# A change to a kernel

A Trainium2 kernel in Tile for eight cores. Each change is traced through the code before it is run; then its result is given, and at the end why.

## The inputs

From the reference program:

~~~python
D_MODEL = 1024
BATCH = 1
SEQ = 256
DEPTH = 2
HEAD_DIM = 64
ROPE_THETA = 10000.0
LN_EPS = 1e-5
A_HEADS = 8
IDX_HEADS = 8
IDX_DIM = 32
DSA_TOPK = 256
DSA_Q_BLOCK = 128
B_HEADS = 8
MOBA_BLOCK = 256
MOBA_TOPK = 3
MOBA_Q_CHUNK = 32
C_HEADS = 16
DILATED_CFG = ((128, 1), (512, 4), (2048, 16))
BAND_BLOCK = 128
D_FF = 2816
N_EXPERTS = 8
TOP_K = 2
D_FF_EXPERT = 3584
MOE_BLOCK = 256
DEEPNORM_ALPHA = (2 * DEPTH) ** 0.25
DEEPNORM_BETA = (8 * DEPTH) ** -0.25
N_EVEN = (DEPTH + 1) // 2
N_ODD = DEPTH // 2
EVEN_SPLITS = (A_HEADS * HEAD_DIM, HEAD_DIM, HEAD_DIM, IDX_HEADS * IDX_DIM, IDX_DIM, IDX_HEADS,
               B_HEADS * HEAD_DIM, B_HEADS * HEAD_DIM, B_HEADS * HEAD_DIM)
EVEN_IN = sum(EVEN_SPLITS)
EVEN_MIX = (A_HEADS + B_HEADS) * HEAD_DIM
ODD_MIX = C_HEADS * HEAD_DIM
ODD_IN = 3 * ODD_MIX
kernel_name = 'hybrid_dsa_moba_dilated_deepnorm_moe'
F32 = jnp.float32
_drawn_inputs = setup_float32
def setup_float32(seed: int = 0) -> dict:
    key = jax.random.key(0)
    ks = jax.random.split(key, 20)
    def nrm(k, shape, scale):
        return jax.random.normal(k, shape, F32) * scale
    beta = DEEPNORM_BETA
    hd = HEAD_DIM
    even_col = jnp.concatenate([
        jnp.ones((A_HEADS * hd + hd,), F32), jnp.full((hd,), beta, F32),
        jnp.ones((IDX_HEADS * IDX_DIM + IDX_DIM + IDX_HEADS + 2 * B_HEADS * hd,), F32),
        jnp.full((B_HEADS * hd,), beta, F32)])
    odd_col = jnp.concatenate([jnp.ones((2 * ODD_MIX,), F32), jnp.full((ODD_MIX,), beta, F32)])
    d = D_MODEL
    return {
        'x': nrm(ks[0], (BATCH, SEQ, d), 1.0),
        'even_w_in': nrm(ks[1], (N_EVEN, d, EVEN_IN), d ** -0.5) * even_col,
        'even_w_out': nrm(ks[2], (N_EVEN, EVEN_MIX, d), EVEN_MIX ** -0.5 * beta),
        'even_ln1_g': 1.0 + nrm(ks[3], (N_EVEN, d), 0.02),
        'even_ln1_b': nrm(ks[4], (N_EVEN, d), 0.02),
        'even_w1': nrm(ks[5], (N_EVEN, d, D_FF), d ** -0.5),
        'even_w3': nrm(ks[6], (N_EVEN, d, D_FF), d ** -0.5),
        'even_w2': nrm(ks[7], (N_EVEN, D_FF, d), D_FF ** -0.5 * beta),
        'even_ln2_g': 1.0 + nrm(ks[8], (N_EVEN, d), 0.02),
        'even_ln2_b': nrm(ks[9], (N_EVEN, d), 0.02),
        'odd_w_in': nrm(ks[10], (N_ODD, d, ODD_IN), d ** -0.5) * odd_col,
        'odd_w_out': nrm(ks[11], (N_ODD, ODD_MIX, d), ODD_MIX ** -0.5 * beta),
        'odd_ln1_g': 1.0 + nrm(ks[12], (N_ODD, d), 0.02),
        'odd_ln1_b': nrm(ks[13], (N_ODD, d), 0.02),
        'odd_router': nrm(ks[14], (N_ODD, d, N_EXPERTS), d ** -0.5),
        'odd_w1': nrm(ks[15], (N_ODD, N_EXPERTS, d, D_FF_EXPERT), d ** -0.5),
        'odd_w3': nrm(ks[16], (N_ODD, N_EXPERTS, d, D_FF_EXPERT), d ** -0.5),
        'odd_w2': nrm(ks[17], (N_ODD, N_EXPERTS, D_FF_EXPERT, d), D_FF_EXPERT ** -0.5 * beta),
        'odd_ln2_g': 1.0 + nrm(ks[18], (N_ODD, d), 0.02),
        'odd_ln2_b': nrm(ks[19], (N_ODD, d), 0.02),
    }
def setup_float32(seed=0):
    import zlib
    import numpy as np
    out = dict(_drawn_inputs(seed))
    spreads = {}
    factors = {}
    for name, (base, spread) in spreads.items():
        noise = np.random.default_rng([zlib.crc32(name.encode()), seed]).standard_normal(out[name].shape)
        drawn = base * np.exp(spread * noise) if base else spread * noise
        out[name] = __import__('jax').numpy.asarray(drawn.astype(out[name].dtype))
    for name, factor in factors.items():
        out[name] = (out[name] * factor).astype(out[name].dtype)
    return out
def setup_inputs():
    return {k: jnp.asarray(v).astype(jnp.bfloat16) for k, v in setup_float32(0).items()}
~~~

## The kernel

This version passes the check below. Parts that the changes do not touch are left out, as marked.

~~~python
import ml_dtypes
import numpy as np
import concourse.bass as bass
import concourse.tile as tile
from concourse import mybir
BF = mybir.dt.bfloat16
F32 = mybir.dt.float32
I32 = mybir.dt.int32
U32 = mybir.dt.uint32
ALU = mybir.AluOpType
AF = mybir.ActivationFunctionType
AX = mybir.AxisListType
# ... lines 13 to 17 left out
EPS = 1e-5
# ... lines 19 to 29 left out
def _rope(dim):
    inv = 10000.0 ** (-np.arange(0, dim, 2, dtype=np.float64) / dim)
    ang = np.arange(256, dtype=np.float64)[:, None] * inv[None, :]
    return np.cos(ang).T, np.sin(ang).T
def _consts():
    p = np.arange(128)
    t = np.arange(256)
    c, s = _rope(64)
    c64 = c[p % 32]
    s64 = np.where((p % 64 < 32)[:, None], -s[p % 32], s[p % 32])
# ... lines 40 to 46 stand in the diff
    mask = mk1[128:]
    own = np.zeros((8, 128, 512))
    j = np.arange(32)
    for k in range(8):
        tok = 128 * (j // 16) + 16 * k + j % 16
        for g in range(4):
            rows = slice(32 * g, 32 * g + 32)
            own[k, rows, 32 * g:32 * g + 32] = c32[rows][:, tok]
            own[k, rows, 128 + 32 * g:128 + 32 * g + 32] = s32[rows][:, tok]
        own[k, :32, 256:512] = t[None, :] > tok[:, None]
    bf = ml_dtypes.bfloat16
    return rope.astype(bf), mask.astype(np.float32), own.astype(bf)
def kernel(tc, ins, outs):
    nc = tc.nc
    pe, dve, act, pool_e, sp = nc.tensor, nc.vector, nc.scalar, nc.gpsimd, nc.sync
    out = outs[0]
    rope_tab, mask, own = _consts()
    d_blob2 = nc.inline_tensor(rope_tab, "c_rope")
# ... lines 65 to 68 left out
    with ExitStack() as es:
        es.enter_context(tc.manual_schedule(engines={mybir.EngineType.SP}))
        cst = es.enter_context(tc.sbuf_pool(name="cst", bufs=1))
        wk = es.enter_context(tc.sbuf_pool(name="wk", bufs=1))
        sl = es.enter_context(tc.sbuf_pool(name="sl", bufs=1))
        l0es = es.enter_context(ExitStack())
        l0 = l0es.enter_context(tc.sbuf_pool(name="l0", bufs=1))
# ... lines 76 to 79 left out
        def bank(dt=F32):
            return pscur[0].tile([128, 512 if dt == F32 else 1024], dt, name="ps", tag="ps")
        def slot(k, name):
            return sl.tile([128, 6144], BF, name=name, tag=f"s{k}")
        def gate(t, src, eng=None):
            if eng is act:
                act.copy(t[0:1, 0:1], src)
            else:
                (eng or pool_e).tensor_copy(t[0:1, 0:1], src)
        dum = cst.tile([128, 512], BF, name="dum")
        dve.memset(dum[:], 0.0)
        dps = [psd.tile([128, 512], F32, name="dps")]
        def warm(n, N=512, dst=None):
            for t in dst or [dps[0]] * n:
                tc.keep_in_program_order(pe.matmul(t[:, 0:N], dum[:, 0:128], dum[:, 0:N], start=True, stop=True))
        warm(5)
# ... lines 96 to 102 stand in the diff
        wo0 = l0.tile([128, 1024], BF, name="wo0")
        w2t = l0.tile([128, 3, 1024], BF, name="w2t")
        cm = l0.tile([128, 256], F32, name="cm")
        co = l0.tile([128, 256], BF, name="co")
        cau = l0.tile([32, 256], BF, name="cau")
        rtab = l0.tile([128, 1024], BF, name="rtab")
        offs = {}
        def const(nm, pool, shape=(128, 128), dt=BF):
            offs[nm] = pool.tile(list(shape), dt, name="k_" + nm)[:]
            return offs[nm]
        def match(out, pattern, op, cm=1):
            i = onesc if len(pattern) == 1 else onesc.rearrange("p (g j) -> p g j", g=pattern[0][1])
            pool_e.affine_select(out=out, in_=i, pattern=pattern, compare_op=op, fill=0.0, base=0, channel_multiplier=cm)
        onesc = const("ones", cst)
# ... lines 117 to 122 stand in the diff
        e32f = const("e32f", l0, (128, 32), F32)
        dve.tensor_reduce(e32f, ident.rearrange("p (g j) -> p j g", g=4), AX.X, ALU.add)
        e32 = const("e32", l0, (128, 32))
        dve.tensor_copy(e32, e32f)
        pm64 = const("pm64", l0)
        for q in range(2):
            pool_e.tensor_copy(pm64.rearrange("p (a b c) -> p a b c", b=2, c=32)[:, :, q, :], ident.rearrange("p (a b c) -> p a b c", b=2, c=32)[:, :, 1 - q, :])
        tri = const("tri", l0)
        match(tri, [[1, 128]], ALU.is_gt, -1)
        negi = const("negi", l0)
        pool_e.tensor_scalar(negi, ident, -BIG, None, ALU.mult)
        e4 = const("e4", l0)
# ... lines 135 to 143 stand in the diff
            pool_e.tensor_scalar(sel0.rearrange("p (a m) -> p a m", a=2)[:, a, 16 * a:16 * a + 16], e32[:, 0:16], 1.0, None, ALU.mult)
            pool_e.tensor_tensor(sel0.rearrange("p (a m) -> p a m", a=2)[:, a, 16 * a:16 * a + 16], sel0.rearrange("p (a m) -> p a m", a=2)[:, a, 16 * a:16 * a + 16], e32[:, 16:32], ALU.add)
        lt = const("lt", cst)
        pool_e.tensor_scalar(lt, ident, 0.5, None, ALU.mult)
        pool_e.tensor_tensor(lt, lt, tri, ALU.add)
        io = l0.tile([128, 256], I32, name="io")
        pool_e.iota(io[:], pattern=[[1, 256]], base=0, channel_multiplier=0)
        iota0 = const("iota0", cst, (128, 256))
        pool_e.tensor_scalar(iota0, io[:], -127.5, None, ALU.add)
        for j, nm in enumerate(("c32", "s32", "c64", "s64")):
            offs[nm] = rtab[:, 256 * j:256 * j + 256]
# ... lines 155 to 158 left out
        lng = cst.tile([128, 8, 256], BF, name="lng")
        xv = ins["x"][0].rearrange("(t p) d -> p t d", p=128)
        wi = ins["even_w_in"][0].rearrange("(j p) n -> p j n", p=128)
        down = d_own[bass.ds(pid, 1), :, :].rearrange("a p n -> (a p) n")
        act.dma_start(out=xt[:, 1, :], in_=xv[:, 1, :])
# ... lines 164 to 174 stand in the diff
        sp.dma_start(out=w0[:, :, 256:384], in_=wi[:, :, 512:640])
        w1v = ins["even_w1"][0].rearrange("(j p) n -> p j n", p=128)
        w3v = ins["even_w3"][0].rearrange("(j p) n -> p j n", p=128)
        sp.dma_start(out=w1t[:, :, 0:352], in_=w1v)
        sp.dma_start(out=w1t[:, :, 352:704], in_=w3v)
        lnv = wk.tile([4, 8, 256], BF, name="lnv", tag="lnvt")
        LN8 = [f"{nm}_{k}" for nm in ("even_ln1", "even_ln2", "odd_ln1", "odd_ln2") for k in ("g", "b")]
        for i, nm in enumerate(LN8):
            pool_e.dma_start(out=lnv[:, i, :], in_=ins[nm][0].rearrange("(g f) -> g f", g=4))
        for hh in range(2):
            sp.dma_start(out=wo0[64 * hh:64 * hh + 64, :], in_=ins["even_w_out"][0, bass.ds(pid * 64 + 512 * hh, 64), :])
        for j, (f0, fn) in enumerate(FT):
            sp.dma_start(out=w2t[0:fn, j, :], in_=ins["even_w2"][0, f0:f0 + fn, :])
        rt = cst.tile([128, 8, 8], BF, name="rt")
# ... lines 189 to 195 stand in the diff
        w2d = ins["odd_w2"][0, 0].rearrange("(c j p) n -> c p j n", p=128, j=2)
        frames = {}
        PARTS = ((0, 768), (768, 1024))
        def unit(u):
            k = u // 3
            if k not in frames:
# ... lines 202 to 208 stand in the diff
            a, b = PARTS[q]
            return m2(c)[:, 2 * a:2 * b].rearrange("p (j n) -> p j n", j=2)
        def m13(c, w):
            return unit(2 * c + w).rearrange("p (j n) -> p j n", j=8)
# ... lines 213 to 224 stand in the diff
        pinned = [False]
        def pin(inst):
            if pinned[0]:
                tc.keep_in_program_order(inst)
            return inst
        def evac(i, dst, src):
            return dve.tensor_copy(dst, src) if i % 2 == 0 else act.copy(dst, src)
        def collect(parts, n=0, g=None, between=None):
            with tc.collective(replica_groups=G8, shared_outs=[p[0][:] for p in parts], sems=len(parts)) as cc:
                incs = []
                for i, (dst, src, kw) in enumerate(parts):
                    if i and between is not None:
                        src = between()
                    incs.append(cc.remote_dma_broadcast_einops(dst[:], src, remote_sem=cc.sems[i], **kw))
                for i, (dst, src, kw) in enumerate(parts):
# ... lines 240 to 242 left out
        def rope(psq, cc, ss, pm, dst, t1eng=None, order=False):
# ... lines 244 to 257 left out
        class Chain:
# ... lines 259 to 267 left out
            def max_add(self, mk):
                self.src = w2x.tile([128, 256], F32, name=f"sm{self.nm}", tag=f"sm{self.nm}", bufs=1)[:, 0:self.W]
# ... lines 270 to 275 left out
            def exp(self):
                W = self.W
# ... lines 278 to 282 left out
            def norm(self, eng=None):
                W = self.W
# ... lines 285 to 288 left out
            def tr(self, e):
                b = bank(BF)
                W = self.W
# ... lines 292 to 300 left out
        UNITS = ((1, 0, 512), (1, 512, 512), (0, 0, 512), (0, 512, 256), (0, 768, 256))
        UNITS_H = (((0, 0, 512), (1, 0, 512), (0, 512, 256), (1, 512, 256)), ((0, 768, 256), (1, 768, 256)))
        def mix(snd, fn, steps=1):
            bs = {}
            order = [(u, st) for u in range(5) for st in range(steps)]
            if steps > 1:
                order = [(0, 0), (1, 0), (0, 1), (1, 1)] + order[2 * steps:]
            for u, st in order:
                if u not in bs:
                    bs[u] = bank()
                a, c0, w = UNITS[u]
# ... lines 312 to 322 left out
        def snd_tile(by_h=False, nm="snd"):
            if by_h:
                return [(mo, wk)[h].tile([128, 2, b - a], BF, name=f"{nm}m{h}", tag=f"{nm}{h}") for h, (a, b) in enumerate(PARTS)]
            return [wk.tile([128, 1024], BF, name=f"{nm}{h}", tag=f"{nm}{h}") for h in range(2)]
        def exchange(snd, n=0, by_h=False):
            rcv = snd_tile(by_h, "rcv")
            if by_h:
                parts = [(rcv[h], snd[h][:], dict(rearrange="R (S r) a f -> S (R r) a f", sizes={"r": 16})) for h in range(2)]
            else:
                parts = [(rcv[h], snd[h][:], dict(rearrange="R (S r) f -> S (R r) f", sizes={"r": 16})) for h in (1, 0)]
            collect(parts, n, None if by_h else (snd[0][0:1, 1023:1024], act))
            return rcv
        def split_res(res):
            hi = wk.tile([128, 256], BF, name="r_hi", tag="r_hi")
            lo = wk.tile([128, 256], BF, name="r_lo", tag="r_lo")
            act.activation(hi[:], res, AF.Copy, scale=ALPHA)
# ... lines 339 to 391 stand in the diff
            xf = wk.tile([128, 256], F32, name="xf", tag=f"xf{int(tag[1]) % 2}")
            return xf, xb, emit
        def gather_xT(xb, emit, n=0):
            ds = []
            parts = []
            for h in range(2):
                mine = wk.tile([128, 2, 4, 16], BF, name=f"mine{h}", tag=f"mine{h}")
                ev = l0.tile([128, 2, 8, 4, 16], BF, name=f"ev{h}", tag=f"u2{h}")
                emit(xb, 128 * h, 128 * h + 128)
                b = bank(BF)
                pe.transpose(b[:, 0:128], xb[:, h * 128:h * 128 + 128], ident)
                evac(1 - h, mine[:].rearrange("p a g r -> p g a r"), b[:, 0:128].rearrange("p (g a r) -> p g a r", g=4, a=2))
                parts.append((ev, mine[:], dict(repeat="R p a g r -> S p a R g r")))
                ds.append(ev)
            collect(parts, n, (mine[0:1, 1, 3, 15:16], dve))
            return [ds[kt % 2][:, :, :, kt // 2, :] for kt in range(8)]
        for t in range(2):
            for q in range(2):
                b = bank(BF)
                for j in range(4):
                    kt = 4 * q + j
                    pe.transpose(b[:, 128 * j:128 * j + 128], xt[:, t, kt * 128:kt * 128 + 128], ident)
                evac(q, xTh[q][:, :, 128 * t:128 * t + 128], b[:, 0:512].rearrange("p (k t) -> p k t", k=4))
        xTo2 = l0.tile([128, 8, 32], BF, name="xTo2")
# ... lines 416 to 422 stand in the diff
                for g in range(4):
                    tc.keep_in_program_order(pe.matmul(ikb[32 * g:32 * g + 32, 0:256], w0[:, kt, 640:672], xTh[kt // 4][:, kt % 4, :], start=kt == 0, stop=kt == 7,
                                                       tile_position=(0, 32 * g)))
        ikproj(range(4))
        for m in range(2):
            for kt in range(8):
                tc.keep_in_program_order(pe.matmul(iqb[:, 32 * m:32 * m + 32], w0[:, kt, 384 + 128 * m:512 + 128 * m], xTo2[:, kt, :], start=kt == 0, stop=kt == 7))
        iqs = l0.tile([128, 64], BF, name="iqs")
        act.copy(iqs[:], iqb[:, 0:64])
        ikproj(range(4, 8))
        tc.keep_in_program_order(pe.matmul(iqp[:, 0:64], pm32, iqs[:], start=True, stop=True))
        for kt in range(8):
            for g in range(4):
                pe.matmul(iwb[32 * g:32 * g + 32, 0:2], xTo2[:, kt, :], w0[:, kt, 672 + g:680:4], start=kt == 0, stop=kt == 7,
                          tile_position=(0, 32 * g))
# ... lines 438 to 451 left out
        dve.tensor_tensor(ikc[:], ikb[:, 0:256], offs["c32"], ALU.mult)
        iks = l0.tile([128, 256], BF, name="iks")
        dve.tensor_tensor(iks[:], pb[:, 0:256], offs["s32"], ALU.mult)
        scb = [bank(), bank()]
        for j, src in enumerate((ikc, iks)):
# ... lines 457 to 479 left out
        def proj0(cols):
            b = bank()
            for kt in range(8):
                if len(cols) == 1:
                    pe.matmul(b[:, 0:256], w0[:, kt, cols[0]:cols[0] + 128], xTh[kt // 4][:, kt % 4, :], start=kt == 0, stop=kt == 7)
                else:
                    for i, c in enumerate(cols):
                        pe.matmul(b[64 * i:64 * i + 64, 0:256], w0[:, kt, c:c + 64], xTh[kt // 4][:, kt % 4, :], start=kt == 0, stop=kt == 7, tile_position=(0, 64 * i))
            return b
        qT0 = l0.tile([128, 256], BF, name="qT0")
        kT0 = l0.tile([128, 256], BF, name="kT0")
        v0 = l0.tile([128, 2, 128], BF, name="v0")
        def rope_pool(b, dst):
            x1 = w2x.tile([128, 256], BF, name="rp_q")
            act.copy(x1[:], b[:, 0:256])
            pb = bank()
            pe.matmul(pb[:, 0:256], offs["pm64"], x1[:], start=True, stop=True)
            x2 = w2x.tile([128, 256], BF, name="rp_r")
            act.copy(x2[:], pb[:, 0:256])
            t1 = w2x.tile([128, 256], F32, name="rope_1", tag="rope_1")
            pool_e.tensor_tensor(t1[:], x1[:], offs["c64"], ALU.mult)
# ... lines 501 to 506 stand in the diff
        for t in range(2):
            for kt in range(8):
                pe.matmul(vb[:, 128 * t:128 * t + 128], xTh[kt // 4][:, kt % 4, 128 * t:128 * t + 128],
                          w0[:, kt, 192:448].rearrange("p (s n) -> p s n", s=2)[:, :, 0:64], start=kt == 0, stop=kt == 7)
        act.copy(v0[:].rearrange("p t n -> p (t n)"), vb[:, 0:256])
        so = l0.tile([128, 2, 32], BF, name="so")
        pool_e.memset(so[:], 0.0)
        for a in range(2):
            pool_e.tensor_copy(so[:, a, 16 * a:16 * a + 16], ident[:, bass.ds(pidp * 16, 16)])
        xob = bank()
        for a in range(2):
            for g in range(4):
                (tc.keep_in_program_order if a + g == 0 else (lambda i: i))(pe.matmul(xob[32 * g:32 * g + 32, 0:256], so[:, a, :], xt[:, a, 256 * g:256 * g + 256], start=a == 0, stop=a == 1, tile_position=(0, 32 * g)))
        warm(6)
        x_own = l0.tile([128, 256], BF, name="x_own")
        act.copy(x_own[:], xob[:, 0:256])
# ... lines 523 to 543 left out
        for k in range(3):
            sp.dma_start(out=wqkv[:, :, 128 * k:128 * k + 128], in_=wi1[:, :, bass.ds(pid * 128 + 1024 * k, 128)])
        sp.dma_start(out=wo1, in_=ins["odd_w_out"][0])
        stream(NW[1])
        oTs = [l0.tile([128, 128], BF, name=f"oTs{t}", tag=f"oTs{t}") for t in range(2)]
# ... lines 549 to 556 left out
        warm(4)
        for c in A:
            c.max()
            c.exp()
# ... lines 561 to 567 stand in the diff
        warm(1)
        for b, c in zip(B, A):
            b.pv()
            c.pv()
            pin(evac(c.t, oTs[c.t][:], oT[c.t][:, 0:128]))
        pinned[0] = False
        mix(snd, proj([(lambda a: oTs[a][:], wo0)]))
        hl = split_res(x_own[:])
        rcv = exchange(snd, NW[2])
        b = open_sum(hl)
        warm(6)
        x1f, x1b, emit = sum_ln("x1", b, rcv, "even_ln1", (3, 5))
        x1T = gather_xT(x1b, emit, NW[3])
        emit(x1f)
        hl = split_res(x1f[:])
        tc.keep_in_program_order(act.preload_act_table_set("silu_and_others"))
# ... lines 584 to 598 left out
        rcv = exchange(snd, NW[4])
# ... lines 600 to 605 left out
        hl = split_res(x2f[:])
# ... lines 607 to 624 left out
        C = [Chain(f"{'ab'[hh]}{t}", qk1[0], qk1[1], 64 * hh, t, v1, 64 * hh, oT[t], 64 * hh) for t in (1, 0) for hh in range(2)]
# ... lines 626 to 633 left out
        for t in range(2):
            pe.transpose(b[:, 128 * t:128 * t + 128], vT[:, 128 * t:128 * t + 128], ident)
        act.copy(v1[:].rearrange("p t n -> p (t n)"), b[:, 0:256])
        warm(4)
        oTs = [l0.tile([128, 128], BF, name=f"oTs1{t}", tag=f"oTs{t}") for t in range(2)]
        snd = snd_tile()
        pinned[0] = True
        for t in (1, 0):
            cs = [c for c in C if c.t == t]
            for c in cs:
                c.norm()
            for i, c in enumerate(cs):
                c.tr(i)
            warm(2)
            for c in cs:
                c.pv()
            pin(evac(t, oTs[t][:], oT[t][:, 0:128]))
# ... lines 651 to 657 stand in the diff
        pool_e.tensor_copy(rtf[:], rt[:])
        l0es.close()
        mo = es.enter_context(tc.sbuf_pool(name="mo", bufs=1, reuse_waits="tile"))
        pses.close()
# ... lines 662 to 667 left out
        b = open_sum(hl)
        x3f, x3b, emit = sum_ln("x3", b, rcv, "odd_ln1", (2, 3))
        emit(x3f)
        emit(x3b)
        xtk = mo.tile([128, 8, 256], BF, name="xtk")
        gall = mo.tile([128, 2, 8], F32, name="gall")
        tw = mo.tile([32, 8], F32, name="tw")
# ... lines 675 to 687 stand in the diff
            mp = mo.tile([32, 8], F32, name="mp")
            ss = mo.tile([32, 1], F32, name="ss")
            rc = mo.tile([32, 1], F32, name="rc")
            gt = mo.tile([32, 8], F32, name="gt")
            dve.max(tv[:], lg)
            nt = mo.tile([32, 1], F32, name="nt")
            dve.tensor_scalar(nt[:], tv[:, 0:1], -1.0, None, ALU.mult)
            pe8 = mo.tile([32, 8], F32, name="pe8")
            act.activation(pe8[:], lg, AF.Exp, bias=nt[:])
# ... lines 697 to 704 stand in the diff
            warm(2)
            return gt[:]
        stream(2, x3b[0:1, 255:256], act)
        collect([(xtk, x3b[:], dict(repeat="R (k r) f -> S (R r) k f", sizes={"k": 8, "r": 16})),
                 (gall, None, dict(repeat="R (a r) e -> S (R r) a e", sizes={"a": 2, "r": 16}))], between=route)
        hl = split_res(x3f[:])
        own = gall[:, :, bass.ds(pidv, 1)].rearrange("p a o -> p (a o)")
        mm = mo.tile([128, 2], BF, name="mm")
        dve.tensor_scalar(mm[:], own, 0.0, None, ALU.is_gt)
        b3 = bank()
        pe.matmul(b3[:, 0:1], offs["ones"], mm[:, 0:1], start=True, stop=False)
        pe.matmul(b3[:, 0:1], offs["ones"], mm[:, 1:2], start=False, stop=True)
        pos = bank()
        pe.matmul(pos[:, 0:2], offs["lt"], mm[:], start=True, stop=False)
        pe.matmul(pos[:, 1:2], offs["ones"], mm[:, 0:1], start=False, stop=True)
        warm(4)
# ... lines 721 to 724 left out
        Pg = mo.tile([128, 2, 256], BF, name="Pg")
        for a in range(2):
            dve.tensor_scalar(P[:, a, :], offs["iota0"], pos[:, a:a + 1], -128.0, ALU.subtract, ALU.is_equal)
# ... lines 728 to 740 stand in the diff
            else:
                act.activation(dst.shape_from_register(sh2[1]), src.shape_from_register(sh2[1]), AF.Copy)
# ... lines 743 to 749 stand in the diff
            for h in range(2):
                for a in range(2):
                    pe.matmul(b[:, 256 * h:256 * h + 256].shape_from_register(shp), xtk[:, 2 * kp + a, 128 * h:128 * h + 128],
                              P[:, a, :].shape_from_register(shp), start=a == 0, stop=a == 1)
            evac_c(kp, xg[:, 2 * kp:2 * kp + 2, :], b[:, :].rearrange("p (k t) -> p k t", k=2))
        pses.close()
        pses = ExitStack()
        psa = pses.enter_context(tc.psum_pool(name="psa", bufs=1, reuse_waits="tile"))
        acc = [psa.tile([128, 512], F32, name=f"acc{i}") for i in range(4)]
# ... lines 759 to 765 stand in the diff
        def gates():
            pin(dve.tensor_copy(gs[:], own))
# ... lines 768 to 778 stand in the diff
                    if sb:
# ... lines 780 to 791 stand in the diff
                b = z[2 * (c % 2) + w]
                for f in range(2):
                    for kt in range(8):
                        pe.matmul(b[:, 256 * f:256 * f + 256].shape_from_register(shp), m13(c, w)[:, kt, 128 * f:128 * f + 128],
                                  xg[:, kt, :].shape_from_register(shp), start=kt == 0, stop=kt == 7)
                bs.append(b)
            sg = mo.tile([128, 512], F32, name="sg2", tag=f"sg2_{c % 2}")
            act.activation(sg[:], bs[0][:, :], AF.Silu)
            hm = mo.tile([128, 2, 256], BF, name="hm", tag=f"hm_{c}")
            dve.tensor_tensor(hm[:].rearrange("p f t -> p (f t)"), sg[:], bs[1][:, :], ALU.mult)
            hms[c] = hm
        LAST = 2
        def stage2(c, q):
            n = NCH - LAST * q
            for kt in range(PARTS[q][0] // 128, PARTS[q][1] // 128):
                for f in range(2):
                    k = 128 * kt - PARTS[q][0]
                    pe.matmul(acc[kt // 2][:, 256 * (kt % 2):256 * (kt % 2) + 256].shape_from_register(shp), m2part(c, q)[:, f, k:k + 128],
                              hms[c][:, f, :].shape_from_register(shp), start=c == 0 and f == 0 and kt % 2 == 0,
                              stop=c == n - 1 and f == 1 and kt % 2 == 1)
        snd = snd_tile(True)
        def bring(q):
            k0, k1 = PARTS[q][0] // 128, PARTS[q][1] // 128
            for i in range(k0 // 2, k1 // 2):
                evac_c(i, yT[:, 2 * i:2 * i + 2, :], acc[i][:].rearrange("p (k t) -> p k t", k=2))
        def turn(b, sb, c, n, start, stop):
            for j in range(n):
                o, l, r = b[:, 128 * j:128 * j + 128], yT[:, c + j, 128 * sb:128 * sb + 128], ident
                if sb:
                    o, r = o.shape_from_register(sx[128]), r.shape_from_register(sx[128])
                pe.matmul(o, l, r, start=start and j == 0, stop=stop and j == n - 1)
# ... lines 823 to 834 stand in the diff
                for sb in range(2):
                    turn(z[i + 2 * sb], sb, c, n, True, True)
                to_y(z[i], z[2 + i], c, n, (act, dve)[i], (dve, act)[i])
        def slots(c, start, stop):
            for f in range(2):
                pe.matmul(z[0][:, 0:256], hms[c][:, f, 0:128], m2part(c, 1)[:, f, :], start=start and f == 0, stop=stop and f == 1)
            for f in range(2):
                pe.matmul(z[1][:, 0:256].shape_from_register(sx[256]), hms[c][:, f, 128:256], m2part(c, 1)[:, f, :].shape_from_register(sx[256]),
                          start=start and f == 0, stop=stop and f == 1)
        def combine(q):
            for i, (a, c0, w) in enumerate(UNITS_H[q]):
                b = ((acc[0], acc[1], acc[2], z[2]), (acc[3], z[3]))[q][i]
                pe.matmul(b[:, 0:w], Gm[:, 0, 128 * a:128 * a + 128], y[:, 0, c0:c0 + w], start=True, stop=False)
                for k in range(0, w, 256):
                    pe.matmul(b[:, k:k + 256].shape_from_register(sx[256]), Gm[:, 1, 128 * a:128 * a + 128],
                              y[:, 1, c0 + k:c0 + k + 256].shape_from_register(sx[256]), start=False, stop=k + 256 == w)
                evac(i + 1, snd[q][:, a, c0 - PARTS[q][0]:c0 - PARTS[q][0] + w], b[:, 0:w])
        for c in range(NCH):
# ... lines 853 to 860 stand in the diff
                stream(NCH)
        tc.keep_in_program_order(act.preload_act_table_set("natural_log_exp_and_others"))
        for c in range(NCH):
# ... lines 864 to 866 left out
        for c in range(NCH - LAST):
# ... lines 868 to 872 left out
            elif c == 6:
                combine(0)
        bring(1)
        for c in range(NCH - LAST, NCH):
# ... lines 877 to 885 left out
        rcv = exchange(snd, by_h=True)
# ... lines 887 to 900 left out
~~~

## The check

Each version is built for the chip and then run in the instruction-level simulator with its race detector on. The run must end, and the outputs must be finite and agree with the reference within bounds. A version can fail by a data race, a semaphore race, a deadlock, NaN or inf, wrong values, a read of memory that it has not written, or a refusal by the build. The simulator fills memory that was never written with NaN and refuses most reads of bytes that still belong to an earlier tile. Tile gives a tile its slot at its first write; tiles of one tag take their slots in the order in which the code first writes them, while other ready work may be reordered; a deadlock over slots is found when the kernel is built.

## Change 1, to the kernel above

~~~diff
--- before.py
+++ after.py
@@ -40,7 +40,7 @@
     c, s = _rope(32)
     c32 = c[p % 16]
     s32 = np.where((p % 32 < 16)[:, None], -s[p % 16], s[p % 16])
-    rope = np.concatenate([c32, s32, c64, s64], 1)
+    rope = np.concatenate([c32, s32, c64, -s64], 1)[:32]
     d = t[:, None] - t[None, :]
     mult = ((d >= 0) & (d <= 128)).astype(np.float64) + ((d >= 0) & (d % 4 == 0)) + ((d >= 0) & (d % 16 == 0))
     mk1 = np.where(mult > 0, 8.0 * np.log(np.maximum(mult, 1.0)), -BIG)
@@ -96,7 +96,9 @@
         tc.keep_in_program_order(act.preload_act_table_set("natural_log_exp_and_others"))
         pidv = dve.partition_id()
         pidp = pool_e.partition_id()
-        xt = slot(7, "xt")[:, 0:2048].rearrange("p (t d) -> p t d", t=2)
+        s7 = slot(7, "xt")
+        rt32 = s7[0:32, 2048:3072]
+        xt = s7[:, 0:2048].rearrange("p (t d) -> p t d", t=2)
         w0 = slot(8, "w0")[:, 0:5440].rearrange("p (k n) -> p k n", k=8)
         w1t = slot(9, "w1t")[:, 0:5632].rearrange("p (k n) -> p k n", k=8)
         xTh = [l0.tile([128, 4, 256], BF, name=f"xT{h}", tag=f"u2{h}") for h in range(2)]
@@ -117,6 +119,11 @@
         pool_e.memset(onesc, 1.0)
         ident = const("id", cst)
         match(ident, [[-1, 128]], ALU.is_equal)
+        bc = const("bc", l0, (128, 256))
+        for j in range(2):
+            for a in range(2):
+                pool_e.tensor_scalar(bc[0:32, 128 * j:128 * j + 128].rearrange("p (b a c) -> p b a c", b=2, a=2)[:, :, a, :],
+                                     ident[0:32, 0:32].unsqueeze(1).to_broadcast([32, 2, 32]), -1.0 if j == 1 and a == 0 else 1.0, None, ALU.mult)
         pm32 = const("pm32", l0)
         for q in range(2):
             pool_e.tensor_copy(pm32.rearrange("p (a b c) -> p a b c", b=2, c=16)[:, :, q, :], ident.rearrange("p (a b c) -> p a b c", b=2, c=16)[:, :, 1 - q, :])
@@ -135,9 +142,9 @@
         match(e4.rearrange("p (g j) -> p g j", g=4), [[-1, 4], [0, 32]], ALU.is_equal)
         lnm = const("lnm", cst, (128, 128), F32)
         pool_e.tensor_scalar(lnm.rearrange("p (g j) -> p g j", g=4), e32.unsqueeze(1).to_broadcast([128, 4, 32]), 1.0 / 1024.0, None, ALU.mult)
-        epsv = const("epsv", cst, (128, 4), F32)
+        epsv = const("epsv", cst, (128, 2), F32)
         pool_e.memset(epsv, 0.0)
-        pool_e.memset(epsv[:, 2:3], 256.0 * EPS)
+        pool_e.memset(epsv[:, 1:2], 256.0 * EPS)
         sel0 = const("sel", cst, (128, 64))
         pool_e.memset(sel0, 0.0)
         for a in range(2):
@@ -164,11 +171,11 @@
         sp.dma_start(out=xt[:, 0, :], in_=xv[:, 0, :])
         for h in range(2):
             sp.dma_start(out=w0[:, 4 * h:4 * h + 4, 384:680], in_=wi[:, 4 * h:4 * h + 4, 640:936])
-        sp.dma_start(out=rtab[:, 0:512], in_=d_blob2[:, 0:512])
+            if h == 0:
+                sp.dma_start(out=rt32, in_=d_blob2[:, :])
         sp.dma_start(out=co[:], in_=down[:, 0:256])
         sp.dma_start(out=cau[:], in_=down[0:32, 256:512])
         sp.dma_start(out=w0[:, :, 0:64], in_=wi[:, :, bass.ds(pid * 64, 64)])
-        sp.dma_start(out=rtab[:, 512:1024], in_=d_blob2[:, 512:1024])
         sp.dma_start(out=w0[:, :, 64:128], in_=wi[:, :, bass.ds(pid * 64 + 936, 64)])
         sp.dma_start(out=w0[:, :, 128:192], in_=wi[:, :, bass.ds(pid * 64 + 1448, 64)])
         sp.dma_start(out=w0[:, :, 192:256], in_=wi[:, :, bass.ds(pid * 64 + 1960, 64)])
@@ -189,7 +196,8 @@
         sp.dma_start(out=cm[:], in_=d_mblob[:, :])
         sp.dma_start(out=rt[:].rearrange("p (g h) e -> p g (h e)", h=2), in_=ins["odd_router"][0].rearrange("(g p h) e -> p g (h e)", g=4, h=2))
         NCH = 14
-        NW = (2, 3, 6, 11, 5, 14, 5)
+        NW = (2, 3, 6, 12, 6, 15, 6)
+        HALVED = (10, 27, 41, 46)
         FRAMES = (0, 1, 2, 3, 4, 5, 6, 7, 10, 9, 8)
         w1d = ins["odd_w1"][0, 0].rearrange("(j p) n -> p j n", p=128)
         w3d = ins["odd_w3"][0, 0].rearrange("(j p) n -> p j n", p=128)
@@ -202,7 +210,11 @@
                 frames[k] = slot(FRAMES[k], f"frame{k}")
             return frames[k][:, 2048 * (u % 3):2048 * (u % 3) + 2048]
         nthird = [0]
-        order = [(u, h) for u in range(2 * NCH) for h in range(2)] + [(2 * NCH + c, q) for q in range(2) for c in range(NCH)]
+        order = [(u, (4 * h, 4)) for u in range(2 * NCH) for h in range(2)]
+        for i in HALVED[::-1]:
+            u, (k, n) = order[i]
+            order[i:i + 1] = [(u, (k, 2)), (u, (k + 2, 2))]
+        order += [(2 * NCH + c, q) for q in range(2) for c in range(NCH)]
         def m2(c):
             return unit(2 * NCH + c if c < 5 else c - 5)
         def m2part(c, q):
@@ -213,12 +225,12 @@
         def stream(n, src=None, eng=None):
             for u, h in order[nthird[0]:nthird[0] + n]:
                 c, k = u // 2, u % 2
-                t = m13(c, k)[:, 4 * h:4 * h + 4, :] if u < 2 * NCH else m2part(u - 2 * NCH, h)
+                t = m13(c, k)[:, h[0]:h[0] + h[1], :] if u < 2 * NCH else m2part(u - 2 * NCH, h)
                 if src is not None:
                     gate(t[:, 0, :], src, eng)
                     src = None
                 if u < 2 * NCH:
-                    sp.dma_start(out=t, in_=(w1d, w3d)[k][:, 4 * h:4 * h + 4, 256 * c:256 * c + 256])
+                    sp.dma_start(out=t, in_=(w1d, w3d)[k][:, h[0]:h[0] + h[1], 256 * c:256 * c + 256])
                 else:
                     sp.dma_start(out=t, in_=w2d[u - 2 * NCH][:, :, PARTS[h][0]:PARTS[h][1]])
             nthird[0] += n
@@ -339,53 +351,44 @@
             tc.keep_in_program_order(dve.scalar_tensor_tensor(lo[:], res, ALPHA, hi[:], ALU.mult, ALU.subtract))
             return hi, lo
         def open_sum(hl):
-            bs = [bank() for q in range(2)]
-            for q in range(2):
-                for j in range(2):
-                    pe.matmul(bs[q][:, 0:128], ident, hl[j][:, 128 * q:128 * q + 128], start=j == 0, stop=False)
+            b = bank()
+            for j in range(2):
+                pe.matmul(b[:, 0:256], ident, hl[j][:], start=j == 0, stop=False)
             b2 = bank()
-            pe.matmul(b2[:, 0:4], lnm, epsv, start=True, stop=False)
-            return bs + [b2]
+            pe.matmul(b2[:, 0:2], lnm, epsv, start=True, stop=False)
+            return b, b2
         def sum_ln(tag, bs, rcv, which, fill=(0, 0), by_h=False):
             sel = offs["sel"].rearrange("p (a m) -> p a m", a=2)
-            def add(q, g, a, src):
-                pe.matmul(bs[q][32 * g:32 * g + 32, 0:128], sel[:, a, :], src, start=False, stop=a == last, tile_position=(0, 32 * g))
+            b, b2 = bs
+            def add(g, src, last):
+                pe.matmul(b[32 * g:32 * g + 32, 0:256], sel[:, a, :], src, start=False, stop=last, tile_position=(0, 32 * g))
             if by_h:
-                last = 1
                 for h in range(2):
                     for a in range(2):
-                        for q in range(2):
-                            for g in range(PARTS[h][0] // 256, PARTS[h][1] // 256):
-                                c0 = 256 * g + 128 * q - PARTS[h][0]
-                                add(q, g, a, rcv[h][:, a, c0:c0 + 128])
+                        for g in range(PARTS[h][0] // 256, PARTS[h][1] // 256):
+                            c0 = 256 * g - PARTS[h][0]
+                            add(g, rcv[h][:, a, c0:c0 + 256], a == 1)
             else:
-                last = 0
                 for a in (1, 0):
-                    for q in range(2):
-                        for g in range(4):
-                            add(q, g, a, rcv[a][:, 256 * g + 128 * q:256 * g + 128 * q + 128])
+                    for g in range(4):
+                        add(g, rcv[a][:, 256 * g:256 * g + 256], a == 0)
             warm(fill[0])
-            st = wk.tile([128, 4], F32, name="ln_s", tag="ln_s")
+            st = wk.tile([128, 2], F32, name="ln_s", tag="ln_s")
             jk = wk.tile([128, 256], F32, name="ln_j", tag="ln_j")
             r = wk.tile([128, 256], F32, name="ln_r", tag="ln_r")
-            b2 = bs[2]
-            for q in range(2):
-                tc.keep_in_program_order(act.activation(jk[:, 128 * q:128 * q + 128], bs[q][:, 0:128], AF.Square, accum_out=st[:, 2 + q:3 + q]))
-                o = 1 - q
-                tc.keep_in_program_order(dve.tensor_scalar(r[:, 128 * o:128 * o + 128], bs[o][:, 0:128], 1.0, 0.0, ALU.mult, ALU.add, accum_out=st[:, o:o + 1]))
-            pe.matmul(b2[:, 0:4], lnm, st[:], start=False, stop=True)
+            tc.keep_in_program_order(dve.tensor_scalar(r[:], b[:, 0:256], 1.0, 0.0, ALU.mult, ALU.add, accum_out=st[:, 0:1]))
+            tc.keep_in_program_order(act.activation(jk[:], r[:], AF.Square, accum_out=st[:, 1:2]))
+            pe.matmul(b2[:, 0:2], lnm, st[:], start=False, stop=True)
             warm(fill[1])
-            nm = wk.tile([128, 1], F32, name="ln_m", tag="ln_m")
-            dve.tensor_scalar(nm[:], b2[:, 0:1], -1.0, b2[:, 1:2], ALU.mult, ALU.subtract)
             w = wk.tile([128, 1], F32, name="ln_w", tag="ln_w")
-            dve.scalar_tensor_tensor(w[:], nm[:], nm[:], b2[:, 3:4], ALU.mult, ALU.subtract, reverse1=True)
+            dve.tensor_scalar(w[:], b2[:, 0:1], b2[:, 0:1], b2[:, 1:2], ALU.mult, ALU.subtract)
             lv = wk.tile([128, 1], F32, name="ln_lv", tag="ln_lv")
-            act.activation(lv[:], b2[:, 2:3], AF.Ln, bias=w[:])
+            act.activation(lv[:], w[:], AF.Ln, scale=-1.0)
             rstd = wk.tile([128, 1], F32, name="ln_rs", tag="ln_rs")
             act.activation(rstd[:], lv[:], AF.Exp, scale=-0.5)
             t = wk.tile([128, 256], F32, name="ln_t", tag="ln_t")
             i = LN8.index(which + "_g")
-            dve.scalar_tensor_tensor(t[:], r[:], nm[:], lng[:, i, :], ALU.add, ALU.mult)
+            dve.scalar_tensor_tensor(t[:], r[:], b2[:, 0:1], lng[:, i, :], ALU.subtract, ALU.mult)
             def emit(dst, c0=0, c1=256):
                 dve.scalar_tensor_tensor(dst[:, c0:c1], t[:, c0:c1], rstd[:], lng[:, i + 1, c0:c1], ALU.mult, ALU.add)
             xb = wk.tile([128, 256], BF, name="xb", tag="xb")
@@ -416,7 +419,14 @@
         for a in range(2):
             for q in range(2):
                 dve.tensor_copy(xTo2[:, 4 * q:4 * q + 4, 16 * a:16 * a + 16], xTh[q][:, :, bass.ds(pidv * 16 + 128 * a, 16)])
-        warm(3)
+        warm(1)
+        def spread(t, cs):
+            b = bank()
+            for i, (j, w) in enumerate(cs):
+                tc.keep_in_program_order(pe.matmul(b[:, 512 // len(cs) * i:512 // len(cs) * i + w], bc[0:32, 128 * j:128 * j + 128],
+                                                   rt32[:, t + 256 * i:t + 256 * i + w], start=i == 0, stop=i == len(cs) - 1))
+            act.copy(rtab[:, t:t + 512], b[:, :])
+        spread(0, [(0, 512)])
         iqb, iwb, ikb, iqp = bank(), bank(), bank(), bank()
         def ikproj(kts):
             for kt in kts:
@@ -501,6 +511,7 @@
             t2 = w2x.tile([128, 256], F32, name="rope_2")
             pool_e.tensor_tensor(t2[:], x2[:], offs["s64"], ALU.mult)
             pool_e.tensor_tensor(dst, t1[:], t2[:], ALU.add)
+        spread(512, [(0, 256), (1, 256)])
         rope_pool(proj0([0]), qT0[:])
         rope_pool(proj0([256, 128]), kT0[:])
         vb = bank()
@@ -561,7 +572,7 @@
         for c in B:
             c.norm()
             c.tr(c.t)
-        warm(2)
+        warm(3)
         for c in A:
             c.norm()
             c.tr(1 - c.t)
@@ -651,7 +662,7 @@
         pinned[0] = False
         mix(snd, proj([(lambda a: oTs[a][:], wo1)]))
         rcv = exchange(snd, NW[6])
-        warm(2)
+        warm(5)
         identf = cst.tile([128, 128], F32, name="identf")
         rtf = cst.tile([128, 8, 8], F32, name="rtf")
         pool_e.tensor_copy(identf[:], ident)
@@ -675,13 +686,13 @@
         pool_e.memset(tw[:], 3e38)
         def route():
             x3T = mo.tile([128, 8, 32], F32, name="x3T")
+            for h in range(2):
+                b = bank()
+                pe.transpose(b[:, 0:128], x3f[:].rearrange("p (c h) -> p h c", h=2)[:, h, :], identf[:])
+                evac(h, x3T[:].rearrange("p (g h) r -> p h g r", h=2)[:, h], b[:, 0:128].rearrange("p (g r) -> p g r", g=4))
             b = bank()
-            for h in range(2):
-                pe.transpose(b[:, h * 128:h * 128 + 128], x3f[:].rearrange("p (c h) -> p h c", h=2)[:, h, :], identf[:])
-            e = evac(1, x3T[:].rearrange("p (g h) r -> p h g r", h=2), b[:, 0:256].rearrange("p (h g r) -> p h g r", h=2, g=4))
-            b = bank()
-            for kt in range(8):
-                pe.matmul(b[0:32, 0:8], x3T[:, kt, :], rtf[:, kt, :], start=kt == 0, stop=kt == 7)
+            for i, kt in enumerate((0, 2, 4, 6, 1, 3, 5, 7)):
+                pe.matmul(b[0:32, 0:8], x3T[:, kt, :], rtf[:, kt, :], start=i == 0, stop=i == 7)
             lg = b[0:32, 0:8]
             tv = mo.tile([32, 8], F32, name="tv")
             m12 = mo.tile([32, 8], F32, name="m12")
@@ -697,8 +708,8 @@
             tc.keep_in_program_order(act.preload_act_table_set("silu_and_others"))
             dve.tensor_copy(tw[:, 0:2], tv[:, 0:2])
             dve.match_replace(m12[:], tw[:], lg, REPL)
+            stream(4 * NCH + len(HALVED) + 5 - nthird[0], m12[0:1, 0:1], dve)
             dve.scalar_tensor_tensor(mp[:], m12[:], REPL, pe8[:], ALU.is_equal, ALU.mult, accum_out=ss[:])
-            stream(4 * NCH + 5 - nthird[0], ss[0:1, 0:1], dve)
             dve.reciprocal(rc[:], ss[:])
             dve.tensor_scalar(gt[:], mp[:], rc[:], None, ALU.mult)
             warm(4, dst=z)
@@ -728,13 +739,11 @@
         nreg = pe.value_load(cnt[0:1, 0:1], min_val=1, max_val=256)
         shp = pe.shape_register(0)
         pe.move_shape([shp], [[(1, nreg)]])
-        sw = {}
-        sh2, cr = [], []
+        sh2 = []
         for e in (dve, act):
             r = e.value_load(cnt[0:1, 0:1], min_val=1, max_val=256)
             sh2.append(e.shape_register(0))
             e.move_shape([sh2[-1]], [[(1, r), (256, 2)]])
-            cr.append((e, r))
         def evac_c(i, dst, src):
             if i % 2 == 0:
                 dve.tensor_copy(dst.shape_from_register(sh2[0]), src.shape_from_register(sh2[0]))
@@ -743,7 +752,6 @@
         yT = mo.tile([128, 8, 256], BF, name="yT")
         pool_e.memset(yT[:], 0.0)
         y = mo.tile([128, 2, 1024], BF, name="y")
-        pool_e.memset(y[:, 1, :], 0.0)
         xg = mo.tile([128, 8, 256], BF, name="xg")
         for kp in range(4):
             b = z[kp]
@@ -759,7 +767,7 @@
         hms, sx = {}, {}
         fl = pe.shape_register(3)
         Gm = mo.tile([128, 2, 256], BF, name="Gm")
-        pool_e.memset(Gm[:, 1, :], 0.0)
+        dve.memset(acc[1][:, 0:256], 0.0)
         pin = tc.keep_in_program_order
         def fill():
             pin(pe.matmul(z[3][:, 0:448].shape_from_register(fl), dum[:, 0:128], dum[:, 0:448].shape_from_register(fl), start=True, stop=True))
@@ -768,11 +776,6 @@
             for a in range(2):
                 pin(dve.tensor_scalar(Pg[:, a, :], P[:, a, :], gs[:, a:a + 1], None, ALU.mult))
         def late():
-            n1 = (nreg - 1) // 128
-            for k in (128, 256):
-                sx[k] = pe.shape_register(k // 128)
-                pin(pe.move_shape([sx[k]], [[(1, n1 * (k - 1) + 1)]]))
-            pin(pe.move_shape([fl], [[(1, (318 - nreg) // 256 * 447 + 1)]]))
             for sb in range(2):
                 for a in range(2):
                     o, r = acc[sb][:, 128 * a:128 * a + 128], ident
@@ -780,12 +783,7 @@
                         o, r = o.shape_from_register(sx[128]), r.shape_from_register(sx[128])
                     pin(pe.matmul(o, Pg[:, a, 128 * sb:128 * sb + 128], r, start=a == 0, stop=a == 1))
             pin(act.copy(Gm[:, 0, :], acc[0][:, 0:256]))
-            for e, r in cr:
-                for k, w in ((1, 511), (2, 255)):
-                    sw[e, k] = e.shape_register(k)
-                    pin(e.move_shape([sw[e, k]], [[(1, (r - 1) // 128 * w + 1)]]))
-            d, r = Gm[:, 1, 0:256], acc[1][:, 0:256]
-            pin(dve.tensor_copy(d.shape_from_register(sw[dve, 2]), r.shape_from_register(sw[dve, 2])))
+            pin(dve.tensor_copy(Gm[:, 1, :], acc[1][:, 0:256]))
         def stage1(c):
             bs = []
             for w in range(2):
@@ -823,12 +821,7 @@
         def to_y(b, b1, c, n, e0, e1):
             w = 128 * n
             (e0.copy if e0 is act else e0.tensor_copy)(y[:, 0, 128 * c:128 * c + w], b[:, 0:w])
-            d, r, k = y[:, 1, 128 * c:128 * c + w], b1[:, 0:w], sw[e1, 1] if n == 4 else sw[e1, 2]
-            d, r = d.shape_from_register(k), r.shape_from_register(k)
-            if e1 is act:
-                act.activation(d, r, AF.Copy)
-            else:
-                e1.tensor_copy(d, r)
+            (e1.copy if e1 is act else e1.tensor_copy)(y[:, 1, 128 * c:128 * c + w], b1[:, 0:w])
         def bring0():
             bring(0)
             for i, (c, n) in enumerate(((0, 4), (4, 2))):
@@ -853,8 +846,14 @@
             stage1(c)
             if c == 0:
                 gates()
-            elif c == 2:
+            elif c in (1, 2):
+                n1 = (nreg - 1) // 128
+                sx[128 * c] = pe.shape_register(c)
+                pin(pe.move_shape([sx[128 * c]], [[(1, n1 * (128 * c - 1) + 1)]]))
+            elif c == 3:
                 late()
+            elif c == 5:
+                pin(pe.move_shape([fl], [[(1, (318 - nreg) // 256 * 447 + 1)]]))
             if c < 5:
                 stream(2 if c < 4 else 1)
             elif c == 5:
~~~

### Trace

1. Hunks in order.
 - `_consts`: `rope` becomes 32 rows, last block `-s64`.
 - `s7`, `rt32`: columns 2048:3072 of slot 7, partitions 0:32.
 - `bc`: new [128,256] bf16 in `l0`, partitions 0:32 written by Pool.
 - `epsv`: 4 columns become 2.
 - DMAs: two `rtab` loads become one `rt32` load.
 - `NW`, `HALVED`, `order`, `stream`: four half loads are split in two.
 - `open_sum`/`sum_ln`: one 256-column bank instead of two, statistics of 2 columns, `nm` gone.
 - `spread`: PE and ScalarE now fill `rtab`.
 - Warm counts change. `route`: two transpose banks, new kt order, earlier `stream`.
 - Tail: `sw`, `cr`, the memsets of `y[:,1]` and `Gm[:,1]` go; `acc[1]` memset comes; shape moves go to c = 1, 2, 5 and `late` to c = 3; `to_y` copies full width.

2. Rope values. Does 32 rows suffice? `c64 = c[p % 32]` and `c32[p % 16]` repeat every 32 rows, and `s32` flips sign with period 32. `s64` is -s on rows 0..31 of each 64, +s on the rest, so `-s64` rows 0..31 hold +s. In `bc`, output column is 64b+32a+c, with value `ident[k,c]` times -1 for j = 1, a = 0. Hence output partition m < 32 gets -s, 32..63 gets +s, 64..95 -s. This equals the old table. One nonzero product per output makes the copy back to bf16 exact. `own` still uses the unsliced arrays.

3. Operands of `spread`. `bc[0:32, ...]` and `rt32` both start at partition 0 with K = 32. Call one: i = 0, columns 0:512 of an F32 bank, j = 0, source 0:512 (c32, s32), 512 fp32 being one bank. Call two: i = 0 covers 0:256 from `rt32[:, 512:768]`; i = 1 covers 256:512 from 768:1024 with start False. Does the second add to stale data? The Trainium skill's PSUM page says the first `first_mm` clears the bits of the whole 2 KiB bank, so the second overwrites; the two are kept in program order. All 512 columns are written before `act.copy(rtab[:, t:t + 512], b[:, :])`.

4. Writers before readers. `ident` is written by `match` immediately before `bc`; shapes are [32,2,32] on both sides. `rt32` is loaded by SP, [32,1024] on both sides, disjoint from `xt` (0:2048). `spread(0, ...)` precedes the `ikc` multiply by `offs["c32"]`; `spread(512, ...)` precedes `rope_pool`. Slot 7 is next taken by `frame7`, whose first DMA is far later; the tile release includes the PE reads of `rt32`, which need no later SP transfer. `bc` adds 512 bytes per partition; the total cannot be formed.

5. Streaming counts. Old running sums were 2, 5, 11, 22, 27, 41, 46; new are 2, 5, 11, 23, 29, 44, 50. Splits sit at old entries 10, 27, 41, 46, inserted from the back so indices stay valid. New 11 ends on half of entry 10; 23 ends after entry 21; 29 ends on half of 27; 44 on half of 41; 50 on half of 46. Do extra halves touch a frame early? Entry 27 is unit 13, frame 4, begun at entry 24; 41 is unit 20, frame 6, begun at 36; 46 is unit 23, frame 7, begun at 42. No slot is claimed earlier. `stream(2)` gives 52, route streams 60+5-52 = 13 to 65, the loop 2·4+1 = 9 to 74, then 14 to 88 = 60+28. Tuples `(k, n)` slice 4+4 or 2+2 rows, and the w2 entries keep an integer `h`.

6. Layer norm sum. `open_sum` writes 256 columns with start on j = 0 and adds on j = 1. `add` then covers partitions 32g..32g+31. Non-`by_h`: a = 1 then a = 0, sources 256g:256g+256, stop at a = 0. `by_h`: h = 0 gives g = 0,1,2 at c0 = 0,256,512 of width 768; h = 1 gives g = 3 at c0 = 0 of width 256. The coverage is the same as before.

7. Statistics. `lnm` sums four groups over 1024, so `b2[:,0]` is the mean and `b2[:,1]` is E[x²] plus 4·256·EPS/1024 = EPS. `w` = mean² − E[x²] − EPS, negative of variance plus EPS, and `Ln` with scale -1.0 receives the positive value. `t` = (r − mean)·g. Does the `w` instruction take too many PSUM inputs? The Trainium skill's PSUM page says at most one tensor input from PSUM, pointer scalars not counted; `b2[:,0:1]` is the one tensor. `Square` now reads `r`, a tracked dependency on VectorE's write. The `b2` bank stays live until `t`, and one fewer bank is held, so slots loosen.

8. `route`. Each h transposes to its own bank, columns 0:128, and evacuates into `[:, h]` of the (g h) view, shape [128,4,32]. kt = 2g+h, so kt 0,2,4,6 need h = 0 first; start and stop follow i. The old `e` is not read in the printed remainder. The gate source `m12` is written by `match_replace` just before; the gated element is overwritten by the DMA.

9. Shape registers. `late` at c = 3 uses `sx[128]`, moved at c = 1 (value n1·127+1); `sx[256]` is moved at c = 2 (n1·255+1) and first used in later functions. `fl` moves at c = 5; the printed stage-1 loop calls no `fill`, so its uses follow. `sw` has no printed use left.

10. `Gm[:,1,:]` without its Pool memset. `late` with n1 = 0 writes one column in each 128 block of `acc[1]`. The other columns of 0:256 are zero from `dve.memset(acc[1][:, 0:256], 0.0)`, fp32 into PSUM, legal for VectorE. The a = 0 start clears bits only, not data, and a = 1 then overwrites its own columns. The full copy thus reads only written values; with count ≤ 128 the written columns are zero too, as no token has slot ≥ 128. Stage 2 begins `acc[1]` afterwards with its own start.

11. `y[:,1,:]` without its memset. With n1 = 0, `turn` and `slots` write only the first column of each of their output pieces, yet `to_y` copies full width. Is the rest unwritten? `warm(4, dst=z)` writes columns 0:512 of every `z` bank with zeros, and `stage1` leaves finite products over them. So the copied rest is stale but finite. `combine` multiplies what it reads of `y[:,1,:]` by `Gm[:,1]`, zero there, and on a single output column. With n1 = 1 the registers are 128 and 256, so all columns are true. The calls for columns 768:1024 are left out; `bring0` covers 0:768.

12. Bank use by the two evacuating engines is tracked per tile as whole-bank reads; ScalarE and VectorE in `to_y` read different banks, `z[i]` and `z[2+i]`.

13. Weighing. No fault was met. The riskiest new access is the full-width read of `z[2 + i]` in `to_y`, closed by `warm(4, dst=z)` together with the zeroed `acc[1]`. Remaining risk is the left-out lines and 512 bytes in `l0`. The forecast is a pass.

Verdict before the run: it passes the check (chance of passing: 87 in 100).

### Result

The version passed the check.

## Why change 1 passed

A near version was refused by the build:

~~~text
ValueError: I-693: both tensor inputs of this Vector instruction are in PSUM, and the engine takes the second as zeros. Copy one of them to SBUF first
I-693 was traced at kernel.py:385
~~~

From that version to this one (the hunks that bear on the fault; 11 others are left out):

~~~diff
--- before.py
+++ after.py
@@ -345,43 +352,35 @@
             return hi, lo
         def open_sum(hl):
-            bs = [bank() for q in range(2)]
-            for q in range(2):
-                for j in range(2):
-                    pe.matmul(bs[q][:, 0:128], ident, hl[j][:, 128 * q:128 * q + 128], start=j == 0, stop=False)
+            b = bank()
+            for j in range(2):
+                pe.matmul(b[:, 0:256], ident, hl[j][:], start=j == 0, stop=False)
             b2 = bank()
             pe.matmul(b2[:, 0:2], lnm, epsv, start=True, stop=False)
-            return bs + [b2]
+            return b, b2
         def sum_ln(tag, bs, rcv, which, fill=(0, 0), by_h=False):
             sel = offs["sel"].rearrange("p (a m) -> p a m", a=2)
-            def add(q, g, a, src):
-                pe.matmul(bs[q][32 * g:32 * g + 32, 0:128], sel[:, a, :], src, start=False, stop=a == last, tile_position=(0, 32 * g))
+            b, b2 = bs
+            def add(g, src, last):
+                pe.matmul(b[32 * g:32 * g + 32, 0:256], sel[:, a, :], src, start=False, stop=last, tile_position=(0, 32 * g))
             if by_h:
-                last = 1
                 for h in range(2):
                     for a in range(2):
-                        for q in range(2):
-                            for g in range(PARTS[h][0] // 256, PARTS[h][1] // 256):
-                                c0 = 256 * g + 128 * q - PARTS[h][0]
-                                add(q, g, a, rcv[h][:, a, c0:c0 + 128])
+                        for g in range(PARTS[h][0] // 256, PARTS[h][1] // 256):
+                            c0 = 256 * g - PARTS[h][0]
+                            add(g, rcv[h][:, a, c0:c0 + 256], a == 1)
             else:
-                last = 0
                 for a in (1, 0):
-                    for q in range(2):
-                        for g in range(4):
-                            add(q, g, a, rcv[a][:, 256 * g + 128 * q:256 * g + 128 * q + 128])
+                    for g in range(4):
+                        add(g, rcv[a][:, 256 * g:256 * g + 256], a == 0)
             warm(fill[0])
-            st = wk.tile([128, 2, 2], F32, name="ln_s", tag="ln_s")
+            st = wk.tile([128, 2], F32, name="ln_s", tag="ln_s")
             jk = wk.tile([128, 256], F32, name="ln_j", tag="ln_j")
             r = wk.tile([128, 256], F32, name="ln_r", tag="ln_r")
-            b2 = bs[2]
-            for q in range(2):
-                tc.keep_in_program_order(act.activation(jk[:, 128 * q:128 * q + 128], bs[q][:, 0:128], AF.Square, accum_out=st[:, q, 1:2]))
-                o = 1 - q
-                tc.keep_in_program_order(dve.tensor_scalar(r[:, 128 * o:128 * o + 128], bs[o][:, 0:128], 1.0, 0.0, ALU.mult, ALU.add, accum_out=st[:, o, 0:1]))
-            for q in range(2):
-                pe.matmul(b2[:, 0:2], lnm, st[:, q, :], start=False, stop=q == 1)
+            tc.keep_in_program_order(dve.tensor_scalar(r[:], b[:, 0:256], 1.0, 0.0, ALU.mult, ALU.add, accum_out=st[:, 0:1]))
+            tc.keep_in_program_order(act.activation(jk[:], r[:], AF.Square, accum_out=st[:, 1:2]))
+            pe.matmul(b2[:, 0:2], lnm, st[:], start=False, stop=True)
             warm(fill[1])
             w = wk.tile([128, 1], F32, name="ln_w", tag="ln_w")
-            dve.scalar_tensor_tensor(w[:], b2[:, 0:1], b2[:, 0:1], b2[:, 1:2], ALU.mult, ALU.subtract)
+            dve.tensor_scalar(w[:], b2[:, 0:1], b2[:, 0:1], b2[:, 1:2], ALU.mult, ALU.subtract)
             lv = wk.tile([128, 1], F32, name="ln_lv", tag="ln_lv")
             act.activation(lv[:], w[:], AF.Ln, scale=-1.0)
~~~

The place that could most easily break is the variance instruction in `sum_ln`: the mean and the mean square both sit in the PSUM bank `b2`. The line that keeps it right is `dve.tensor_scalar(w[:], b2[:, 0:1], b2[:, 0:1], b2[:, 1:2], ALU.mult, ALU.subtract)`. Its one tensor input is `b2[:, 0:1]`; the repeated mean and `b2[:, 1:2]` are per-partition pointer scalars. It yields mean² − (E[x²] + EPS), which `Ln` with `scale=-1.0` turns into the log of variance plus EPS.

The near version wrote `dve.scalar_tensor_tensor(w[:], b2[:, 0:1], b2[:, 0:1], b2[:, 1:2], ALU.mult, ALU.subtract)`. There the first and last operands are tensors, both in PSUM, and only the middle one is a scalar. I-693 says exactly that: both tensor inputs are in PSUM and the second is taken as zeros. The rule is in the message and in the Trainium skill's PSUM page, which allows one PSUM tensor input, pointer scalars not counted. With zeros there, `w` would be mean², and `Ln` would get a negative number (not run). The original code avoided it by writing the negated mean to `nm` in SBUF, so its `w` instruction had one PSUM tensor input, `b2[:, 3:4]`.

The later `t` instruction has only SBUF tensors, `r` and `lng`, with `b2[:, 0:1]` as its scalar.

On a chip. No chip run of this version is shown, and a pass in the simulator leaves that open.

The trace in hindsight. The forecast was right. Step 7 decided it: it asked whether `w` takes too many PSUM inputs and counted one tensor. Step 11 is false in "on a single output column": with n1 = 0 the register is 1 for each 256-column piece, so a 512-wide unit in `combine` has two such columns; the zero in `Gm[:,1]` still closes it. The recounted stream sums (23, 29, 44, 50, 52, 65, 74, 88) hold. Step 9 on `fl` and step 11 on columns 768:1024 rested in part on left-out lines. The pass settles, for the simulator, the doubts over `l0` space, the shape moves and the copies without the Pool memsets.

To carry over. When a change drops an SBUF intermediate and reads PSUM statistics directly on VectorE, count the tensor inputs by operand position: in `scalar_tensor_tensor` the last operand is a tensor, in `tensor_scalar` both extra operands are scalars (pointers or constants), and at most one tensor may be in PSUM.
